# A change to a kernel

A Trainium2 kernel in Tile for eight cores. Each change is traced through the code before it is run; then its result is given, and at the end why.

## The inputs

From the reference program:

~~~python
D_MODEL = 1024
BATCH = 1
SEQ = 1024
DEPTH = 1
CHUNK = 64
EPS = 1e-6
CONV_CH = D_MODEL
CONV_WIDTH = 31
SGU_CH = D_MODEL
SGU_GROUPS = 8
SGU_GROUP_CH = SGU_CH // SGU_GROUPS
SGU_BLOCK = 128
IN_WIDTH = 2 * CONV_CH + 2 * SGU_CH + 2 * D_MODEL
PEER_HEADS = 8
PEER_N_KEYS = 128
PEER_N_EXPERTS = PEER_N_KEYS * PEER_N_KEYS
PEER_TOPK = 16
PEER_D_KEY = 256
PEER_D_HALF = PEER_D_KEY // 2
PEER_TOKEN_BLOCK = 128
kernel_name = "hybrid_conv_sgu_peer_adaln_block"
_drawn_inputs = setup_float32
def setup_float32(seed: int = 0) -> dict:
    key = jax.random.key(0)
    ks = jax.random.split(key, 24)
    f32 = jnp.float32
    L, D = DEPTH, D_MODEL
    def nrm(k, shape, scale):
        return jax.random.normal(k, shape, f32) * scale
    return {
        "x": nrm(ks[0], (BATCH, SEQ, D), 1.0),
        "c": nrm(ks[1], (BATCH, D), 1.0),
        "w_ada": nrm(ks[2], (L, D, 6 * D), 0.5 * D ** -0.5),
        "b_ada": nrm(ks[3], (L, 6 * D), 0.01),
        "g_norm1": 1.0 + nrm(ks[4], (L, D), 0.02),
        "w_in": nrm(ks[5], (L, D, IN_WIDTH), D ** -0.5),
        "conv_dw_w": nrm(ks[6], (L, CONV_WIDTH, CONV_CH), CONV_WIDTH ** -0.5),
        "conv_dw_b": nrm(ks[7], (L, CONV_CH), 0.01),
        "conv_ln_g": 1.0 + nrm(ks[8], (L, CONV_CH), 0.02),
        "conv_ln_b": nrm(ks[9], (L, CONV_CH), 0.01),
        "w_conv_out": nrm(ks[10], (L, CONV_CH, D), CONV_CH ** -0.5),
        "sgu_ln_g": 1.0 + nrm(ks[11], (L, SGU_CH), 0.02),
        "sgu_ln_b": nrm(ks[12], (L, SGU_CH), 0.01),
        "w_spatial": nrm(ks[13], (L, SGU_GROUPS, SGU_BLOCK, SGU_BLOCK), SGU_BLOCK ** -0.5),
        "b_spatial": 1.0 + nrm(ks[14], (L, SGU_GROUPS, SGU_BLOCK), 0.02),
        "w_sgu_out": nrm(ks[15], (L, SGU_CH, D), SGU_CH ** -0.5),
        "w_out": nrm(ks[16], (L, D, D), D ** -0.5),
        "g_norm2": 1.0 + nrm(ks[17], (L, D), 0.02),
        "w_query": nrm(ks[18], (L, D, PEER_HEADS * PEER_D_KEY), D ** -0.5),
        "sub_keys": nrm(ks[19], (L, PEER_HEADS, 2, PEER_N_KEYS, PEER_D_HALF), PEER_D_HALF ** -0.5),
        "expert_u": nrm(ks[20], (L, PEER_N_EXPERTS, D), D ** -0.5),
        "expert_v": nrm(ks[21], (L, PEER_N_EXPERTS, D), 1.0),
        "g_final": 1.0 + nrm(ks[22], (D,), 0.02),
    }
def setup_float32(seed=0):
    import zlib
    import numpy as np
    out = dict(_drawn_inputs(seed))
    spreads = {}
    factors = {'g_norm1': 3.98,
     'conv_dw_b': 64.0,
     'conv_ln_g': 200.0,
     'conv_ln_b': 200.0,
     'sgu_ln_g': 99.017,
     'sgu_ln_b': 200.0,
     'b_spatial': 85.835,
     'g_final': 22.046,
     'g_norm2': 46.895}
    for name, (base, spread) in spreads.items():
        noise = np.random.default_rng([zlib.crc32(name.encode()), seed]).standard_normal(out[name].shape)
        drawn = base * np.exp(spread * noise) if base else spread * noise
        out[name] = jnp.asarray(drawn.astype(out[name].dtype))
    for name, factor in factors.items():
        out[name] = (out[name] * factor).astype(out[name].dtype)
    return out
def setup_inputs():
    return {k: jnp.asarray(v).astype(jnp.bfloat16) for k, v in setup_float32(0).items()}
~~~

## The kernel

This version passes the check below. Parts that the changes do not touch are left out, as marked.

~~~python
from concourse import mybir
import concourse.bass as bass
from concourse.masks import make_identity
from concourse.kernels.custom_comms.mesh import tile_mesh_einops_device
BF = mybir.dt.bfloat16
F32 = mybir.dt.float32
U32 = mybir.dt.uint32
ALU = mybir.AluOpType
ACT = mybir.ActivationFunctionType
AX = mybir.AxisListType
EIGHT = ("core_a", "core_b", "hbm")
GROUPS = [list(range(8))]
EPS = 1e-6
DVE_TAPS = 19
ND = 96
NS = 32
STEPS = 32
PT = 32
GT = 7
GS = 9
SPANS = ((0, 32, 0), (32, 32, 32), (64, 16, 96), (80, 16, 0), (96, 32, 64))
def input_shard_spec():
    return {
        "w_ada": (None, None, EIGHT),
        "b_ada": (None, EIGHT),
        "conv_dw_w": (None, None, EIGHT),
        "conv_dw_b": (None, EIGHT),
    }
def kernel(tc, ins, outs):
    nc = tc.nc
    V, S, T = nc.vector, nc.scalar, nc.tensor
    pid = nc.sync.partition_id()
    def a2a(out, in_, pattern):
        tile_mesh_einops_device(tc, out, in_, rearrange=pattern, replica_groups=GROUPS)
    def gather(out, in_, pattern):
        tile_mesh_einops_device(tc, out, in_, repeat=pattern, replica_groups=GROUPS)
    with tc.sbuf_pool(name="sb", bufs=1) as pool, tc.psum_pool(name="ps", bufs=1) as pp, \
            tc.manual_schedule(engines={mybir.EngineType.PE, mybir.EngineType.SP, mybir.EngineType.DVE, mybir.EngineType.Activation, mybir.EngineType.Pool}):
        def t2(shape, dtype=BF, name="t2"):
            return pool.tile(shape, dtype, name=name, tag="t2k", bufs=8)
        def t4(shape, dtype=F32, name="t4"):
            return pool.tile(shape, dtype, name=name, tag="t4k", bufs=4)
        def mm(shape, dtype=F32, name="mm"):
            return pp.tile(shape, dtype, name=name, tag="mm", bufs=6)
        def sm(shape, dtype=F32, name="sm"):
            return pp.tile(shape, dtype, name=name, tag="sm", bufs=2)
        def keep(shape, dtype, name):
            return pool.tile(shape, dtype, name=name)
# ... lines 49 to 60 left out
        def rsqrt(out, in_, scale=1.0):
            n, f = out.shape
            V.tensor_scalar(out=out, in0=in_, scalar1=scale, scalar2=EPS, op0=ALU.mult, op1=ALU.add)
            nc.gpsimd.tensor_tensor(out=out, in0=out, in1=mhalf[0:n, 0:f], op=ALU.pow)
# ... lines 65 to 67 left out
        DEP = mybir.DependencyInfo(mybir.DependencyClass.Sync, mybir.DependencyReason.DATA)
        def load(out, in_, after=None):
            d = nc.sync.dma_start(out=out, in_=in_)
            if after is not None:
                tc.add_manual_dep(d.ins, after.ins.name, DEP, reason="keep the exchange's path free")
            if len(issued) >= 4:
                tc.add_manual_dep(d.ins, issued[-4].ins.name, DEP, reason="pace the loads")
            issued.append(d)
        def rows(eng, tile_, dst, ap, n):
            eng.dma_start(out=tile_[dst:dst + n, :], in_=ap.rearrange("o (r c) -> (o r) c", c=128))
        rows(nc.sync, cr, 0, ins["c"][:, :], 8)
        rows(S, cr, 8, ins["b_ada"][:, :], 6)
        rows(S, cr, 14, ins["g_norm1"][:, :], 8)
        xt = pool.tile([128, 8, 1024], BF, name="xt", tag="s16a")
        for i in range(4):
            nc.sync.dma_start(out=xt[:, i, :], in_=ins["x"][0, i * 128:(i + 1) * 128, :])
        wada = pool.tile([128, 8, 768], BF, name="wada", tag="wada")
        wav = ins["w_ada"][0].rearrange("(k p) c -> p k c", p=128)
        for q in range(4):
            nc.sync.dma_start(out=wada[:, 2 * q:2 * q + 2, :], in_=wav[:, 2 * q:2 * q + 2, :])
        win = pool.tile([128, 6, 8, 128], BF, name="win", tag="gr0")
        wiv = ins["w_in"][0].rearrange("(k p) (s g c) -> p s k g c", p=128, s=6, g=8)
        def load_win(s_, eng_load):
            eng_load(win[:, s_], wiv[:, s_, :, bass.ds(pid, 1), :].rearrange("p k o c -> p k (o c)"))
        for s_ in (1, 0):
            load_win(s_, lambda o, i: nc.sync.dma_start(out=o, in_=i))
        nc.sync.dma_start(out=vr[0:31, :], in_=ins["conv_dw_w"][0])
        rows(nc.sync, vr, 31, ins["conv_dw_b"][:, :], 1)
        rows(nc.sync, vr, 32, ins["conv_ln_g"][:, :], 8)
        rows(nc.sync, vr, 40, ins["conv_ln_b"][:, :], 8)
        rows(nc.sync, vr, 48, ins["g_norm2"][:, :], 8)
        nc.sync.dma_start(out=vr[56:64, :], in_=ins["g_final"].rearrange("(r c) -> r c", c=128))
        UT = pool.tile([128, 8, 2048], BF, name="UT", tag="s32u")
        sgu = pool.tile([128, 6, 1024], BF, name="sgu", tag="s32q")
        wsr, gB, bB, bsB, xo, dr_ = (sgu[:, i, :] for i in range(6))
        wsr = wsr.rearrange("p (g j) -> p g j", g=8)
        dr = dr_.rearrange("p (g j) -> p g j", g=8)
        cps = sm([128, 22], BF, name="cps")
        T.transpose(cps[:], cr[0:22, :], ident[0:22, 0:22])
        vc = keep([128, 22], F32, "vc")
        V.tensor_copy(vc[:], cps[:])
        th = keep([128, 8], F32, "thc")
        S.activation(out=th[:], in_=vc[:, 0:8], func=ACT.Tanh, scale=0.5)
        cs = keep([128, 8], F32, "cs")
        V.scalar_tensor_tensor(out=cs[:], in0=th[:], scalar=1.0, in1=vc[:, 0:8], op0=ALU.add, op1=ALU.mult)
        c2 = keep([128, 8, 2], BF, "c2")
        V.tensor_scalar(out=c2[:, :, 0], in0=cs[:], scalar1=0.5, scalar2=None, op0=ALU.mult)
        V.scalar_tensor_tensor(out=c2[:, :, 1], in0=cs[:], scalar=0.5, in1=c2[:, :, 0], op0=ALU.mult, op1=ALU.subtract)
        ssq = keep([128, 8], F32, "ssq")
        rr = keep([128, 8], F32, "rr")
        def stats(hf):
            for i in range(4 * hf, 4 * hf + 4):
                junk = UT[:, i, 0:1024]
                if i % 2 == 0:
                    S.activation(out=junk, in_=xt[:, i, :], func=ACT.Square, accum_out=ssq[:, i:i + 1])
                else:
                    V.scalar_tensor_tensor(out=junk, in0=xt[:, i, :], scalar=1.0, in1=xt[:, i, :],
                                           op0=ALU.mult, op1=ALU.mult, accum_out=ssq[:, i:i + 1])
            cl = slice(4 * hf, 4 * hf + 4)
            rsqrt(rr[:, cl], ssq[:, cl], 1.0 / 1024)
        def diag(hf):
            for i in range(4 * hf, 4 * hf + 4):
                if i % 2:
                    S.activation(out=dr[:, i, :], in_=ident[:], func=ACT.Copy, scale=rr[:, i:i + 1])
                else:
                    V.tensor_scalar(out=dr[:, i, :], in0=ident[:], scalar1=rr[:, i:i + 1], scalar2=None, op0=ALU.mult)
        nT = pool.tile([128, 8, 1024], BF, name="nT", tag="s16b")
        def xhat_mm(hf, k):
            ps = mm([128, 512], name="xps")
            for i in range(4):
                T.matmul(ps[:, i * 128:(i + 1) * 128], lhsT=xt[:, 4 * hf + i, k * 128:(k + 1) * 128],
                         rhs=dr[:, 4 * hf + i, :], start=True, stop=True)
            return ps
        def xhat_out(hf, k, ps):
            dst = nT[:, k, hf * 512:(hf + 1) * 512]
            if k % 2 == 0:
                S.activation(out=dst, in_=ps[:], func=ACT.Identity, scale=sc1[:, k:k + 1], bias=modT[:, k:k + 1])
            else:
                V.tensor_scalar(out=dst, in0=ps[:], scalar1=sc1[:, k:k + 1], scalar2=modT[:, k:k + 1],
                                op0=ALU.mult, op1=ALU.add)
        stats(0)
# ... lines 149 to 151 left out
        for g, ks in ((0, range(6)), (1, range(6, 8))):
            for j in range(6):
                for k in ks:
                    T.matmul(mps[:, g, j, :], lhsT=wada[:, k, j * 128:(j + 1) * 128], rhs=c2[:, k, :],
                             start=(k == ks[0]), stop=(k == ks[-1]))
        modl = keep([128, 6], F32, "modl")
        V.tensor_reduce(out=modl[:], in_=mps[:].rearrange("p g j h -> p j g h"), axis=AX.XY, op=ALU.add)
        modb = keep([128, 6], F32, "modb")
        V.tensor_tensor(out=modb[:], in0=modl[:], in1=vc[:, 8:14], op=ALU.add)
# ... lines 161 to 173 left out
        uring = pool.tile([128, 6, 1024], BF, name="uring", tag="wada")
        uraw = []
        euv = ins["expert_u"].rearrange("o (r i p) d -> (o r) i p d", r=8, p=128)
        def load_u(n):
            for i in range(len(uraw), min(len(uraw) + n, done_u[0] + 6, 16)):
                u_ = uring[:, i % 6, :]
                load(u_, euv[bass.ds(pid, 1), i].rearrange("o p d -> (o p) d"))
                uraw.append(u_)
        done_u = [0]
        def u_transposes(n, pick=lambda i: True):
            for i in range(done_u[0], min(done_u[0] + n, 16)):
                load_u(i + 1 - len(uraw) if i >= len(uraw) else 0)
                ps = sm([128, 8, 128], BF, name="ups")
                for k in range(8):
                    T.transpose(ps[:, k, :], uraw[i][:, k * 128:(k + 1) * 128], ident[:])
                if pick(i):
                    S.activation(out=UT[:, :, i * 128:(i + 1) * 128], in_=ps[:], func=ACT.Copy)
                else:
                    V.tensor_copy(UT[:, :, i * 128:(i + 1) * 128], ps[:])
                done_u[0] += 1
                load_u(1)
        load_u(6)
        wcs = pool.tile([128, 2, 8, 1024], BF, name="wcs", tag="s32w")
# ... lines 197 to 201 left out
        V.scalar_tensor_tensor(out=sc1[:], in0=modT[:, 8:16], scalar=1.0, in1=vc[:, 14:22], op0=ALU.add, op1=ALU.mult)
# ... lines 203 to 206 left out
        def pT(s_, hf):
            ps = mm([128, 512], name="pps")
            for k in range(8):
                T.matmul(ps[:], lhsT=win[:, s_, k, :], rhs=nT[:, k, hf * 512:(hf + 1) * 512], start=(k == 0), stop=(k == 7))
            return ps
        def zhalf(hf):
            pg = pT(1, hf)
            tg = t2([128, 512], F32, name="tg")
            S.activation(out=tg[:], in_=pg[:], func=ACT.Tanh, scale=0.5)
            pv = pT(0, hf)
            V.scalar_tensor_tensor(out=zp[:, 30 + hf * 512:30 + (hf + 1) * 512], in0=tg[:], scalar=1.0, in1=pv[:],
                                   op0=ALU.add, op1=ALU.mult)
        acc = t4([128, 1024], F32, name="acc")
        first = 31 - DVE_TAPS
        def dve_taps(pairs):
            for hf, k in pairs:
                ah = acc[:, hf * 512:(hf + 1) * 512]
                src = zp[:, k + hf * 512:k + hf * 512 + 512]
                if k == first:
                    V.tensor_scalar(out=ah, in0=src, scalar1=dwh[:, k:k + 1], scalar2=dwb, op0=ALU.mult, op1=ALU.add)
                else:
                    V.scalar_tensor_tensor(out=ah, in0=src, scalar=dwh[:, k:k + 1], in1=ah, op0=ALU.mult, op1=ALU.add)
        for k in range(6):
# ... lines 230 to 233 left out
        T.transpose(vps[:], vr[0:64, :], ident[0:64, 0:64])
        vt = keep([128, 64], F32, "vt")
        V.tensor_copy(vt[:], vps[:])
        dwh = keep([128, 31], F32, "dwh")
        V.tensor_scalar(out=dwh[:], in0=vt[:, 0:31], scalar1=0.5, scalar2=None, op0=ALU.mult)
        dwb, lng, lnb, gn2, gfin = vt[:, 31:32], vt[:, 32:40], vt[:, 40:48], vt[:, 48:56], vt[:, 56:64]
        stats(1)
        diag(1)
        zhalf(0)
        for k in range(8):
            xhat_out(1, k, xhat_mm(1, k))
        V.tensor_scalar(out=g1h[:], in0=modT[:, 16:24], scalar1=0.5, scalar2=None, op0=ALU.mult)
        V.scalar_tensor_tensor(out=sc2[:], in0=modT[:, 32:40], scalar=1.0, in1=gn2, op0=ALU.add, op1=ALU.mult)
        dve_taps([(0, k) for k in range(first, first + 4)])
        zhalf(1)
        dg = keep([128, first, 128], BF, "dg")
        vs = t2([128, 8, 128], name="vs")
        for q in range(2):
            ps = mm([128, 4, 128], name="vps_")
            for i in range(4):
                for k in range(8):
                    T.matmul(ps[:, i, :], lhsT=nT[:, k, (4 * q + i) * 128:(4 * q + i + 1) * 128], rhs=win[:, 3, k, :],
                             start=(k == 0), stop=(k == 7))
            S.activation(out=vs[:, 4 * q:4 * q + 4, :], in_=ps[:], func=ACT.Copy)
            for k in range(q * first // 2, (q + 1) * first // 2):
                S.activation(out=dg[:, k, :], in_=ident[:], func=ACT.Copy, scale=dwh[:, k:k + 1])
        nc.gpsimd.memset(wsr[0:64, :, 64:128], 0.0)
        vrx = t2([128, 8, 128], name="vrx")
        a2a(vrx[:], vs[:], "R p S f -> S p R f")
        us = t2([128, 8, 128], name="us")
        for hf in range(2):
            ps = pT(2, hf)
            S.activation(out=us[:].rearrange("p a b -> p (a b)")[:, hf * 512:(hf + 1) * 512], in_=ps[:], func=ACT.Copy)
        ur = t2([128, 8, 128], name="ur")
        a2a(ur[:], us[:], "R p S f -> S p R f")
        def conv_mm(hf):
            ps = mm([128, 512], name="cps")
            for k in range(first):
                T.matmul(ps[:], lhsT=dg[:, k, :], rhs=zp[:, k + hf * 512:k + hf * 512 + 512], start=(k == 0), stop=(k == first - 1))
            return ps
        zs = t2([128, 8, 128], name="zs")
        def conv_out(hf, ps):
            V.tensor_tensor(out=zs[:].rearrange("p a b -> p (a b)")[:, hf * 512:(hf + 1) * 512], in0=ps[:],
                            in1=acc[:, hf * 512:(hf + 1) * 512], op=ALU.add)
        h0 = [(0, k) for k in range(first + 4, 31)]
        h1 = [(1, k) for k in range(first, 31)]
        both = [x for pr in zip(h0, h1) for x in pr]
        dve_taps(both[:14])
        c0 = conv_mm(0)
        vflat = vrx[:].rearrange("p a b -> p (a b)")
        st6 = keep([128, 2, 6], F32, "st6")
# ... lines 285 to 287 left out
        V.bn_aggr(out=mv[:], in_=st6[:])
        vrs = keep([128, 1], F32, "vrs")
        rsqrt(vrs[:], mv[:, 1:2])
        dve_taps(both[14:])
        conv_out(0, c0)
        vh = t2([128, 1024], name="vh")
        V.tensor_scalar(out=vh[:], in0=vflat, scalar1=mv[:, 0:1], scalar2=vrs[:], op0=ALU.subtract, op1=ALU.mult)
        V.tensor_tensor(out=vh[:], in0=vh[:], in1=gB, op=ALU.mult)
        vl = t2([128, 1024], name="vl")
        V.tensor_tensor(out=vl[:], in0=vh[:], in1=bB, op=ALU.add)
# ... lines 298 to 300 left out
        wsT = t2([128, 8, 128], name="wsT")
        S.activation(out=wsT[:], in_=wps[:], func=ACT.Copy)
        xps = sm([128, 8, 128], BF, name="xops")
        for k in range(8):
            T.transpose(xps[:, k, :], xo[:, k * 128:(k + 1) * 128], ident[:])
        xoT = t2([128, 8, 128], name="xoT")
        S.activation(out=xoT[:], in_=xps[:], func=ACT.Copy)
        c1 = conv_mm(1)
        dve_taps(h1[len(h0):])
        conv_out(1, c1)
        zr = t2([128, 8, 128], name="zr")
        gs_ = pool.tile([128, 8, 2, 128], BF, name="gs_", tag="t4k", bufs=4)
        for s_ in (4, 5):
            for hf in range(2):
                ps = pT(s_, hf)
                S.activation(out=gs_[:, 4 * hf:4 * hf + 4, s_ - 4, :], in_=ps[:].rearrange("p (a b) -> p a b", a=4),
                             func=ACT.Tanh, scale=0.5)
            if s_ == 4:
                for q in range(8):
                    load(wcs[:, 1, q:q + 1], wsv[:, q:q + 1])
                u_transposes(7)
        gr = pool.tile([128, 8, 2, 128], BF, name="gr", tag="t4k", bufs=4)
        a2a(zr[:], zs[:], "R p S f -> S p R f")
        a2a(gr[:].rearrange("p r s f -> p r (s f)"), gs_[:].rearrange("p r s f -> p r (s f)"), "R p S f -> S p R f")
        for q in range(8):
            load(wcs[:, 0, q:q + 1], wcv[:, q:q + 1])
# ... lines 327 to 338 left out
        u_transposes(3)
        zsq = S.activation(out=zq[:, 0:4, :], in_=zr[:, 0:4, :], func=ACT.Square)
        V.tensor_tensor(out=zq[:, 4:8, :], in0=zr[:, 4:8, :], in1=zr[:, 4:8, :], op=ALU.mult)
        load_u(6)
        wo = pool.tile([128, 8, 1024], BF, name="wo", tag="s16a")
# ... lines 344 to 348 left out
        wq = pool.tile([128, 8, 2048], BF, name="wq", tag="s32q")
# ... lines 350 to 358 left out
        V.scalar_tensor_tensor(out=var[:], in0=mu[:, 0:1], scalar=-1.0, in1=mu[:, 0:1], op0=ALU.mult, op1=ALU.mult)
        V.tensor_tensor(out=var[:], in0=var[:], in1=mu[:, 1:2], op=ALU.add)
        V.tensor_scalar(out=var[:], in0=var[:], scalar1=0.0, scalar2=None, op0=ALU.max)
# ... lines 362 to 364 left out
        V.tensor_scalar(out=dz[:, 0, :], in0=identf[:], scalar1=mu[:, 0:1], scalar2=rs[:], op0=ALU.mult, op1=ALU.mult)
        V.tensor_scalar(out=dz[:, 1, :], in0=identf[:], scalar1=rs[:], scalar2=None, op0=ALU.mult)
        mb = t4([128, 8, 128], F32, name="mb")
        def proj(q, w, src):
            ps = mm([128, 4, 128], name="prj")
            for i in range(4):
                for k in range(8):
                    T.matmul(ps[:, i, :], lhsT=w[:, k, (4 * q + i) * 128:(4 * q + i + 1) * 128], rhs=src[:, k, :],
                             start=(k == 0), stop=(k == 7))
            return ps
# ... lines 375 to 419 left out
        V.tensor_scalar(out=dn[:], in0=identf[:], scalar1=r2[:], scalar2=None, op0=ALU.mult)
        skT = t4([128, 16, 128], BF, name="skT")
        def sk_transposes(q):
            ps = sm([128, 8, 128], BF, name="skps")
            for i in range(8):
                T.transpose(ps[:, i, :], skr[:, 8 * q + i, :], ident[:])
            return ps
        sk0 = sk_transposes(0)
        S.activation(out=skT[:, 0:8, :], in_=sk0[:], func=ACT.Copy)
# ... lines 429 to 443 left out
        n2a = pool.tile([128, 8, 8, ND], BF, name="n2a", tag="s16b")
# ... lines 445 to 447 left out
        key = pool.tile([128, 16, 128], U32, name="key", tag="s16a")
# ... lines 449 to 463 left out
        topk = pool.tile([128, 2400], U32, name="topk", tag="gr0")
        used = [0]
        def carve(a, b, dtype):
            n = a * b
            ap = topk[:, used[0]:used[0] + n]
            used[0] += n
            if dtype != U32:
                ap = ap.bitcast(dtype)
            return ap.rearrange("p (a b) -> p a b", a=a)
# ... lines 473 to 485 left out
        Vt = pool.tile([128, 16, 1024], BF, name="Vt", tag="s32q")
# ... lines 487 to 489 left out
        ga_ = pool.tile([128, 16384], BF, name="ga_", tag="s32w")
        ga = ga_[:, 0:16 * 8 * ND].rearrange("p (i r t) -> p i r t", i=16, r=8)
        def phase_a(st):
            i, th_ = divmod(st, 2)
            ps = mm([128, 4, ND], name="aps")
            for k in range(8):
                T.matmul(ps[:], lhsT=UT[:, k, i * 128:(i + 1) * 128], rhs=n2a[:, 4 * th_:4 * th_ + 4, k, 0:ND],
                         start=(k == 0), stop=(k == 7))
            S.activation(out=ga[:, i, 4 * th_:4 * th_ + 4, :], in_=ps[:], func=ACT.Gelu_apprx_tanh)
        phase_a(0)
        scores(3, pend)
        n2r = t2([128, 8, 128], name="n2r")
        for st in range(1, GT):
            phase_a(st)
            if st in (2, 3):
                ps = mm([128, 4, 128], name="nrp")
                for i in range(4):
                    T.matmul(ps[:, i, :], lhsT=n2x[:, 4 * (st - 2) + i].rearrange("p j t -> p (j t)"), rhs=ident[:], start=True, stop=True)
                S.activation(out=n2r[:, 4 * (st - 2):4 * (st - 2) + 4, :], in_=ps[:], func=ACT.Copy)
        tvu = tv.bitcast(U32)
        ix = carve(16, 16, U32)
        V.tensor_scalar(out=ix, in0=tvu, scalar1=127, scalar2=None, op0=ALU.bitwise_and)
        val = carve(16, 16, U32)
        V.tensor_scalar(out=val, in0=tvu, scalar1=0xFFFFFF80, scalar2=None, op0=ALU.bitwise_and)
        ixh = carve(8, 16, U32)
        ixv = ix.rearrange("p (h two) j -> p h two j", two=2)
        valv = val.bitcast(F32).rearrange("p (h two) j -> p h two j", two=2)
        V.tensor_scalar(out=ixh, in0=ixv[:, :, 0, :], scalar1=7, scalar2=None, op0=ALU.logical_shift_left)
        cand = carve(8, 50, F32)
        ce = carve(8, 50, U32)
        def candidates(out, first_, second, op):
            off = 0
            for a, nb in ((0, 16), (1, 8), (2, 5), (3, 4), (4, 3)):
                V.tensor_tensor(out=out[:, :, off:off + nb], in0=first_[:, :, a:a + 1].to_broadcast([128, 8, nb]),
                                in1=second[:, :, 0:nb], op=op)
                off += nb
            for a in (5, 6, 7):
                V.tensor_tensor(out=out[:, :, off:off + 2], in0=first_[:, :, a:a + 1].to_broadcast([128, 8, 2]),
                                in1=second[:, :, 0:2], op=op)
                off += 2
            V.tensor_tensor(out=out[:, :, off:off + 8], in0=first_[:, :, 8:16],
                            in1=second[:, :, 0:1].to_broadcast([128, 8, 8]), op=op)
        candidates(cand, valv[:, :, 0, :], valv[:, :, 1, :], ALU.add)
        candidates(ce, ixh, ixv[:, :, 1, :], ALU.bitwise_or)
        m1 = keep([128, 8], F32, "m1")
        V.tensor_scalar(out=m1[:], in0=cand[:, :, 0], scalar1=1.0, scalar2=None, op0=ALU.add)
        V.tensor_tensor(out=cand, in0=cand, in1=m1[:].unsqueeze(2).to_broadcast([128, 8, 50]), op=ALU.subtract)
        V.scalar_tensor_tensor(out=ce, in0=cand.bitcast(U32), scalar=0xFFFFC000, in1=ce,
                               op0=ALU.bitwise_and, op1=ALU.bitwise_or)
# ... lines 539 to 547 left out
        d2 = carve(8, 16, U32)
        V.tensor_scalar(out=d2, in0=kvu, scalar1=0xFFFFC000, scalar2=None, op0=ALU.bitwise_and)
        e1 = carve(8, 16, U32)
        V.tensor_scalar(out=e1, in0=kvu, scalar1=0x3F80, scalar2=7, op0=ALU.bitwise_and, op1=ALU.logical_shift_right)
        e2 = carve(8, 16, U32)
        V.tensor_scalar(out=e2, in0=kvu, scalar1=127, scalar2=None, op0=ALU.bitwise_and)
        trio = keep([128, 3, 128], BF, "trio")
        V.tensor_copy(trio[:, 0, :], e1.rearrange("p h j -> p (h j)"))
        V.tensor_copy(trio[:, 1, :], e2.rearrange("p h j -> p (h j)"))
        ex = carve(8, 16, F32)
        S.activation(out=ex, in_=d2.bitcast(F32), func=ACT.Exp, bias=1.0)
        esum = keep([128, 8], F32, "esum")
        V.tensor_reduce(out=esum[:], in_=ex, axis=AX.X, op=ALU.add)
        einv = keep([128, 8], F32, "einv")
        V.reciprocal(einv[:], esum[:])
        V.tensor_tensor(out=trio[:, 2, :].rearrange("p (h j) -> p h j", h=8), in0=ex,
                        in1=einv[:].unsqueeze(2).to_broadcast([128, 8, 16]), op=ALU.mult)
        pick = t2([128, 4, 128], name="pick")
        nc.gpsimd.memset(pick[:], 0.0)
        for j in range(4):
            nc.gpsimd.tensor_copy(pick[:, j, j * NS:(j + 1) * NS], ident[:, ND:128])
        sel = keep([128, NS], BF, "sel")
        nc.gpsimd.tensor_copy(sel[:], ident[:, 0:NS])
        for j in range(1, 4):
            nc.gpsimd.tensor_tensor(out=sel[:], in0=sel[:], in1=ident[:, j * NS:(j + 1) * NS], op=ALU.add)
        iot = t2([128, 128, 8], name="iot")
        nc.gpsimd.iota(iot[:], pattern=[[1, 128], [0, 8]], base=0, channel_multiplier=0, allow_small_or_imprecise_dtypes=True)
        for st in range(GT, GS):
            phase_a(st)
        tps = sm([128, 3, 128], BF, name="tps")
        for i in range(3):
            T.transpose(tps[:, i, :], trio[:, i, :], ident[:])
        triT = keep([128, 3, 128], BF, "triT")
        sxp = mm([128, 3, STEPS], name="sxp")
        for j in range(4):
            T.matmul(sxp[:], lhsT=pick[:, j, :], rhs=trio[:].rearrange("p r (s j) -> p r s j", j=4)[:, :, :, j],
                     start=(j == 0), stop=(j == 3))
        sx = keep([128, 3, STEPS], F32, "sx")
        V.tensor_copy(sx[:], sxp[:])
        sidx = keep([128, STEPS], U32, "sidx")
        V.scalar_tensor_tensor(out=sidx[:], in0=sx[:, 0, :], scalar=128.0, in1=sx[:, 1, :], op0=ALU.mult, op1=ALU.add)
        V.tensor_copy(triT[:], tps[:])
        gt_early = pool.tile([128, 2, 8, 16, PT], BF, name="gt_early", tag="gr0")
        Gr, Gsend = [gt_early[:, 0], gt_early[:, 1], ga_[:, 16 * 8 * ND:].rearrange("p (r i t) -> p r i t", r=8, i=16)], []
        def send_g(p, dst):
            a2a(dst.rearrange("p r i t -> p r (i t)"), Gsend[p][:].rearrange("p (s i) t -> p s (i t)", s=8), "R p S f -> S p R f")
        def one_hots(ch):
            t0 = ch * 8
            oa = t2([128, 128, 8], name="oa")
            ob = t2([128, 128, 8], name="ob")
            def bc(r):
                return triT[:, r, t0:t0 + 8].unsqueeze(1).to_broadcast([128, 128, 8])
            V.tensor_tensor(out=oa[:], in0=iot[:], in1=bc(0), op=ALU.is_equal)
            V.tensor_tensor(out=ob[:], in0=iot[:], in1=bc(1), op=ALU.is_equal)
            V.tensor_tensor(out=ob[:], in0=ob[:], in1=bc(2), op=ALU.mult)
            return oa, ob
        def gate_chunk(ch, oa, ob):
            p, c0 = divmod(ch, PT // 8)
            if c0 == 0:
                Gsend.append(pool.tile([128, 128, PT], BF, name="Gs", tag="s16a" if p % 2 else "wada"))
            for q in range(2):
                ps = mm([128, 4, 128], name="gps")
                for t in range(4):
                    T.matmul(ps[:, t, :], lhsT=ob[:, :, q * 4 + t], rhs=oa[:, :, q * 4 + t], start=True, stop=True)
                l0 = c0 * 8 + q * 4
                S.activation(out=Gsend[p][:, :, l0:l0 + 4], in_=ps[:].rearrange("p t j -> p j t"), func=ACT.Copy)
            if c0 == PT // 8 - 1:
                send_g(p, Gr[p])
        def gate_mult(p, i):
            t0, n, _ = SPANS[p]
            V.tensor_tensor(out=ga[:, i, :, t0:t0 + n], in0=ga[:, i, :, t0:t0 + n],
                            in1=Gr[t0 // PT][:, :, i, t0 % PT:t0 % PT + n], op=ALU.mult)
        def fetch(dst, table, st):
            nc.gpsimd.indirect_dma_start(out=dst, out_offset=None, in_=ins[table][0],
                                         in_offset=bass.IndirectOffsetOnAxis(ap=sidx[:, st:st + 1], axis=0))
        urows, nxt = {}, [0, 0, 0]
        dots = keep([128, STEPS], F32, "dots")
        hs = keep([128, STEPS], F32, "hs")
        hsel = keep([128, STEPS, NS], BF, "hsel")
        def fetch_u(n):
            for st in range(nxt[0], min(nxt[0] + n, STEPS)):
                if st % 2 == 0:
                    t_ = t4([128, 2, 1024], BF, name="urow")
                    urows[st], urows[st + 1] = t_[:, 0], t_[:, 1]
                fetch(urows[st], "expert_u", st)
                nxt[0] += 1
        def dot(n):
            for st in range(nxt[1], min(nxt[1] + n, STEPS)):
                r_ = urows.pop(st)
                V.tensor_tensor(out=r_, in0=r_, in1=n2r[:].rearrange("p k c -> p (k c)"), op=ALU.mult)
                S.activation(out=r_, in_=r_, func=ACT.Copy, accum_out=dots[:, st:st + 1])
                nxt[1] += 1
                if st % 4 == 3:
                    g = slice(st - 3, st + 1)
                    S.activation(out=hs[:, g], in_=dots[:, g], func=ACT.Gelu_apprx_tanh)
                    V.tensor_tensor(out=hs[:, g], in0=hs[:, g], in1=sx[:, 2, g], op=ALU.mult)
                    V.tensor_tensor(out=hsel[:, g, :], in0=sel[:].unsqueeze(1).to_broadcast([128, 4, NS]),
                                    in1=hs[:, g].unsqueeze(2).to_broadcast([128, 4, NS]), op=ALU.mult)
                if st % 2:
                    fetch_u(2)
        def vslot(st):
            return vslots[st % 18]
        def fetch_v(n):
            for st in range(nxt[2], min(nxt[2] + n, STEPS)):
                fetch(vslot(st), "expert_v", st)
                nxt[2] += 1
        NCH = ND // 8
        fetch_u(8)
        oh = {}
        for ch in range(2):
            oh[ch] = one_hots(ch)
        vslots = []
        chunk_at = {GS + 2 + ch * 20 // 12: ch for ch in range(NCH)}
        mults = list(range(16))
        for st in range(GS, 32):
            phase_a(st)
            if st in chunk_at:
                ch = chunk_at[st]
                gate_chunk(ch, *oh.pop(ch))
                if ch + 2 < NCH:
                    oh[ch + 2] = one_hots(ch + 2)
                if ch == 2 * PT // 8 - 1:
                    vbuf = pool.tile([128, 8, 1024], BF, name="vbuf", tag="s16a")
                    vslots += [vbuf[:, i, :] for i in range(8)]
            if st >= GS + 2 and st % 5:
                dot(1)
            if st > 24:
                fetch_v(1)
            if st > 19:
                while mults and mults[0] <= st // 2 - 2 and len(mults) > 2 * (31 - st):
                    gate_mult(0, mults.pop(0))
        for i in mults:
            gate_mult(0, i)
        post = pool.tile([128, 16384], BF, name="post", tag="s32u")
        vslots += [post[:, 6144 + i * 1024:7168 + i * 1024] for i in range(10)]
        yx = sm([128, 8, NS], name="yx")
        def sparse_v(c):
            if c == 0:
                T.matmul(yx[:], lhsT=zero[:], rhs=Vt[:, 0, 0:8 * NS], start=True, stop=False, skip_group_check=True)
            for st in range(4 * c, 4 * c + 4):
                for k in range(8):
                    T.matmul(yx[:, k, :], lhsT=vslot(st)[:, k * 128:(k + 1) * 128], rhs=hsel[:, st, :],
                             start=False, stop=(st == STEPS - 1), skip_group_check=True)
        fin_state = {}
        fin_all = pool.tile([128, 1024], BF, name="fin_all")
        fa_all = pool.tile([128, 8, 1024], BF, name="fa_all", tag="s16b")
        def ysend(p, k0, nk):
            t0, n, _ = SPANS[p]
            o = t0 * 64 + k0 * 8 * n
            return post[:, o:o + nk * 8 * n].rearrange("p (s k t) -> p s k t", s=8, k=nk)
        def residual(p, src, ks):
            t0, n, _ = SPANS[p]
            nk = ks.stop - ks.start
            bc = [128, nk, n]
            if p not in fin_state:
                fin_state[p] = (pool.tile([128, 8, PT], BF, name="hg", bufs=2)[:, :, 0:n], pool.tile([128, 8, PT], BF, name="fq", bufs=2)[:, :, 0:n])
            hg, fq = fin_state[p]
            xs = t2([128, 512], F32, name="xs")[:, 0:nk * n].rearrange("p (k t) -> p k t", k=nk)
            if src is None:
                yr = t4([128, 2048], BF, name="yr")[:, 0:8 * nk * n].rearrange("p (r k t) -> p r k t", r=8, k=nk)
                a2a(yr.rearrange("p r k t -> p r (k t)"), ysend(p, ks.start, nk).rearrange("p s k t -> p s (k t)"), "R p S f -> S p R f")
                V.tensor_reduce(out=xs, in_=yr.rearrange("p r k t -> p k t r"), axis=AX.X, op=ALU.add)
                src = xs
            V.tensor_tensor(out=xs, in0=src, in1=modT[:, 40 + ks.start:40 + ks.stop].unsqueeze(2).to_broadcast(bc), op=ALU.mult)
            V.tensor_tensor(out=xs, in0=xs, in1=hT[:, ks, t0:t0 + n], op=ALU.add)
            S.activation(out=fq[:, ks, :], in_=xs, func=ACT.Square)
            V.tensor_tensor(out=hg[:, ks, :], in0=xs, in1=gfin[:, ks].unsqueeze(2).to_broadcast(bc), op=ALU.mult)
        def norm(p):
            hg, fq = fin_state[p]
            n = SPANS[p][1]
            fps = mm([n, 1], name="fps")
            for k in range(8):
                T.matmul(fps[:], lhsT=fq[:, k, :], rhs=ones[:, 0:1], start=(k == 0), stop=(k == 7))
            fs = pool.tile([PT, 1], F32, name="fs", bufs=2)[0:n]
            V.tensor_copy(fs, fps[:])
            fr = pool.tile([PT, 1], F32, name="fr", bufs=2)[0:n]
            rsqrt(fr, fs)
            ops_ = sm([n, 8, 128], BF, name="ops_")
            for k in range(8):
                T.transpose(ops_[:, k, :], hg[:, k, :], ident[:])
            fin_state[p] = (ops_, fr)
        def finish(p):
            ops_, fr = fin_state[p]
            t0, n, base = SPANS[p]
            fin, fa = fin_all[base:base + n], fa_all[base:base + n]
            V.tensor_scalar(out=fin[:, 0:640], in0=ops_[:, 0:5, :].rearrange("p k d -> p (k d)"), scalar1=fr, scalar2=None, op0=ALU.mult)
            S.activation(out=fin[:, 640:1024], in_=ops_[:, 5:8, :].rearrange("p k d -> p (k d)"), func=ACT.Copy, scale=fr)
            gather(fa, fin, "R p f -> S p R f")
            nc.sync.dma_start(out=outs[0][0].rearrange("(r t) d -> t r d", r=8)[t0:t0 + n], in_=fa)
        def v_step(p, k):
            t0, n, _ = SPANS[p]
            last = p == 3
            ps = mm([128, 8, n], name="yps")
            for i in range(16):
                T.matmul(ps[:], lhsT=Vt[:, i, k * 128:(k + 1) * 128], rhs=ga[:, i, :, t0:t0 + n], start=(i == 0), stop=(i == 15))
            nk = 4 if last else 8
            k0 = k // nk * nk
            S.activation(out=ysend(p, k0, nk)[:, :, k - k0, :], in_=ps[:], func=ACT.Copy)
            if p < 3:
                gate_mult(p + 1, 2 * k)
                gate_mult(p + 1, 2 * k + 1)
            if k == k0 + nk - 1:
                residual(p, None, slice(k0, k0 + nk))
        def chunk(c):
            sparse_v(c)
            if c < 4:
                fetch_v(4)
        for k in range(8):
            v_step(0, k)
            dot(2 if k < 4 else 1)
            if k < 5:
                fetch_v(2)
            if k == 6:
                chunk(0)
        for k in range(8):
            v_step(1, k)
            if k < 4:
                dot(2)
            if k == 2:
                norm(0)
            if k == 3:
                finish(0)
            if k % 2:
                chunk(1 + k // 2)
        for k in range(8):
            v_step(2, k)
            if k == 4:
                norm(1)
            if k == 5:
                finish(1)
            if k in (1, 4, 6):
                chunk(5 + (1, 4, 6).index(k))
        residual(4, yx[:], slice(0, 8))
        for k in range(8):
            v_step(3, k)
            if k == 2:
                norm(4)
                finish(4)
            if k == 5:
                norm(2)
                finish(2)
        norm(3)
        finish(3)
~~~

## The check

Each version is built for the chip and then run in the instruction-level simulator with its race detector on. The run must end, and the outputs must be finite and agree with the reference within bounds. A version can fail by a data race, a semaphore race, a deadlock, NaN or inf, wrong values, a read of memory that it has not written, or a refusal by the build. The simulator fills memory that was never written with NaN and refuses most reads of bytes that still belong to an earlier tile. Tile gives a tile its slot at its first write; tiles of one tag take their slots in the order in which the code first writes them, while other ready work may be reordered; a deadlock over slots is found when the kernel is built.

## Change 1, to the kernel above

~~~diff
--- before.py
+++ after.py
@@ -15,10 +15,10 @@
 ND = 96
 NS = 32
 STEPS = 32
-PT = 32
+PT = 48
 GT = 7
-GS = 9
-SPANS = ((0, 32, 0), (32, 32, 32), (64, 16, 96), (80, 16, 0), (96, 32, 64))
+GS = 10
+SPANS = ((0, 32, 0), (32, 48, 64), (80, 16, 0), (96, 32, 32))
 def input_shard_spec():
     return {
         "w_ada": (None, None, EIGHT),
@@ -98,7 +98,7 @@
         rows(nc.sync, vr, 48, ins["g_norm2"][:, :], 8)
         nc.sync.dma_start(out=vr[56:64, :], in_=ins["g_final"].rearrange("(r c) -> r c", c=128))
         UT = pool.tile([128, 8, 2048], BF, name="UT", tag="s32u")
-        sgu = pool.tile([128, 6, 1024], BF, name="sgu", tag="s32q")
+        sgu = pool.tile([128, 8, 1024], BF, name="sgu", tag="s32q")
         wsr, gB, bB, bsB, xo, dr_ = (sgu[:, i, :] for i in range(6))
         wsr = wsr.rearrange("p (g j) -> p g j", g=8)
         dr = dr_.rearrange("p (g j) -> p g j", g=8)
@@ -246,7 +246,7 @@
         V.scalar_tensor_tensor(out=sc2[:], in0=modT[:, 32:40], scalar=1.0, in1=gn2, op0=ALU.add, op1=ALU.mult)
         dve_taps([(0, k) for k in range(first, first + 4)])
         zhalf(1)
-        dg = keep([128, first, 128], BF, "dg")
+        dg = sgu[:, 6:8, :].rearrange("p a b -> p (a b)")[:, 0:first * 128].rearrange("p (k c) -> p k c", k=first)
         vs = t2([128, 8, 128], name="vs")
         for q in range(2):
             ps = mm([128, 4, 128], name="vps_")
@@ -587,10 +587,15 @@
         sidx = keep([128, STEPS], U32, "sidx")
         V.scalar_tensor_tensor(out=sidx[:], in0=sx[:, 0, :], scalar=128.0, in1=sx[:, 1, :], op0=ALU.mult, op1=ALU.add)
         V.tensor_copy(triT[:], tps[:])
-        gt_early = pool.tile([128, 2, 8, 16, PT], BF, name="gt_early", tag="gr0")
-        Gr, Gsend = [gt_early[:, 0], gt_early[:, 1], ga_[:, 16 * 8 * ND:].rearrange("p (r i t) -> p r i t", r=8, i=16)], []
+        gt_early = pool.tile([128, 8192], BF, name="gt_early", tag="gr0")
+        chunk_span = [p for p in range(3) for _ in range(SPANS[p][1] // 8)]
+        def gate_view(ap, p):
+            return ap.rearrange("p (r i t) -> p r i t", r=8, i=16)
+        Gr = [gate_view(ga_[:, 16 * 8 * ND:], 0), gate_view(gt_early[:, 0:6144], 1), gate_view(gt_early[:, 6144:], 2)]
+        Gsend = []
+        gv = pool.tile([128, 8, 1024], BF, name="gv", tag="s16a")
         def send_g(p, dst):
-            a2a(dst.rearrange("p r i t -> p r (i t)"), Gsend[p][:].rearrange("p (s i) t -> p s (i t)", s=8), "R p S f -> S p R f")
+            a2a(dst.rearrange("p r i t -> p r (i t)"), Gsend[p].rearrange("p (s i) t -> p s (i t)", s=8), "R p S f -> S p R f")
         def one_hots(ch):
             t0 = ch * 8
             oa = t2([128, 128, 8], name="oa")
@@ -602,21 +607,27 @@
             V.tensor_tensor(out=ob[:], in0=ob[:], in1=bc(2), op=ALU.mult)
             return oa, ob
         def gate_chunk(ch, oa, ob):
-            p, c0 = divmod(ch, PT // 8)
+            p = chunk_span[ch]
+            t0, n, _ = SPANS[p]
+            c0 = ch - t0 // 8
             if c0 == 0:
-                Gsend.append(pool.tile([128, 128, PT], BF, name="Gs", tag="s16a" if p % 2 else "wada"))
+                if p == 1:
+                    gw = pool.tile([128, 128, n], BF, name="gw", tag="wada")
+                    Gsend.append(gw[:])
+                else:
+                    Gsend.append(gv[:, 2 * p:2 * p + n // 8, :].rearrange("p a b -> p (a b)").rearrange("p (j t) -> p j t", t=n))
             for q in range(2):
                 ps = mm([128, 4, 128], name="gps")
                 for t in range(4):
                     T.matmul(ps[:, t, :], lhsT=ob[:, :, q * 4 + t], rhs=oa[:, :, q * 4 + t], start=True, stop=True)
                 l0 = c0 * 8 + q * 4
                 S.activation(out=Gsend[p][:, :, l0:l0 + 4], in_=ps[:].rearrange("p t j -> p j t"), func=ACT.Copy)
-            if c0 == PT // 8 - 1:
+            if c0 == n // 8 - 1:
                 send_g(p, Gr[p])
         def gate_mult(p, i):
             t0, n, _ = SPANS[p]
             V.tensor_tensor(out=ga[:, i, :, t0:t0 + n], in0=ga[:, i, :, t0:t0 + n],
-                            in1=Gr[t0 // PT][:, :, i, t0 % PT:t0 % PT + n], op=ALU.mult)
+                            in1=Gr[p][:, :, i, :], op=ALU.mult)
         def fetch(dst, table, st):
             nc.gpsimd.indirect_dma_start(out=dst, out_offset=None, in_=ins[table][0],
                                          in_offset=bass.IndirectOffsetOnAxis(ap=sidx[:, st:st + 1], axis=0))
@@ -631,22 +642,32 @@
                     urows[st], urows[st + 1] = t_[:, 0], t_[:, 1]
                 fetch(urows[st], "expert_u", st)
                 nxt[0] += 1
-        def dot(n):
+        hdone = [0]
+        def dot(n, by_dve=False):
             for st in range(nxt[1], min(nxt[1] + n, STEPS)):
                 r_ = urows.pop(st)
-                V.tensor_tensor(out=r_, in0=r_, in1=n2r[:].rearrange("p k c -> p (k c)"), op=ALU.mult)
-                S.activation(out=r_, in_=r_, func=ACT.Copy, accum_out=dots[:, st:st + 1])
+                if by_dve:
+                    V.scalar_tensor_tensor(out=r_, in0=r_, scalar=1.0, in1=n2r[:].rearrange("p k c -> p (k c)"),
+                                           op0=ALU.mult, op1=ALU.mult, accum_out=dots[:, st:st + 1])
+                else:
+                    V.tensor_tensor(out=r_, in0=r_, in1=n2r[:].rearrange("p k c -> p (k c)"), op=ALU.mult)
+                    S.activation(out=r_, in_=r_, func=ACT.Copy, accum_out=dots[:, st:st + 1])
                 nxt[1] += 1
-                if st % 4 == 3:
-                    g = slice(st - 3, st + 1)
-                    S.activation(out=hs[:, g], in_=dots[:, g], func=ACT.Gelu_apprx_tanh)
-                    V.tensor_tensor(out=hs[:, g], in0=hs[:, g], in1=sx[:, 2, g], op=ALU.mult)
-                    V.tensor_tensor(out=hsel[:, g, :], in0=sel[:].unsqueeze(1).to_broadcast([128, 4, NS]),
-                                    in1=hs[:, g].unsqueeze(2).to_broadcast([128, 4, NS]), op=ALU.mult)
                 if st % 2:
                     fetch_u(2)
+                if st % 4 == 1:
+                    weigh(st // 4)
+        def weigh(groups):
+            if groups > hdone[0]:
+                g = slice(4 * hdone[0], 4 * groups)
+                n = g.stop - g.start
+                hdone[0] = groups
+                S.activation(out=hs[:, g], in_=dots[:, g], func=ACT.Gelu_apprx_tanh)
+                V.tensor_tensor(out=hs[:, g], in0=hs[:, g], in1=sx[:, 2, g], op=ALU.mult)
+                V.tensor_tensor(out=hsel[:, g, :], in0=sel[:].unsqueeze(1).to_broadcast([128, n, NS]),
+                                in1=hs[:, g].unsqueeze(2).to_broadcast([128, n, NS]), op=ALU.mult)
         def vslot(st):
-            return vslots[st % 18]
+            return vslots[st % 24]
         def fetch_v(n):
             for st in range(nxt[2], min(nxt[2] + n, STEPS)):
                 fetch(vslot(st), "expert_v", st)
@@ -666,12 +687,16 @@
                 gate_chunk(ch, *oh.pop(ch))
                 if ch + 2 < NCH:
                     oh[ch + 2] = one_hots(ch + 2)
-                if ch == 2 * PT // 8 - 1:
-                    vbuf = pool.tile([128, 8, 1024], BF, name="vbuf", tag="s16a")
-                    vslots += [vbuf[:, i, :] for i in range(8)]
-            if st >= GS + 2 and st % 5:
-                dot(1)
-            if st > 24:
+                if ch == 3:
+                    vslots += [gv[:, i, :] for i in (6, 7, 0, 1, 2, 3)]
+                if ch == 9:
+                    vbuf2 = pool.tile([128, 6, 1024], BF, name="vbuf2", tag="wada")
+                    vslots += [vbuf2[:, i, :] for i in range(6)]
+                if ch == 11:
+                    vslots += [gv[:, i, :] for i in (4, 5)]
+            if st >= GS + 2 and st % 7:
+                dot(1, st % 3 == 0)
+            if (19 < st < 26) or st > 27:
                 fetch_v(1)
             if st > 19:
                 while mults and mults[0] <= st // 2 - 2 and len(mults) > 2 * (31 - st):
@@ -734,57 +759,45 @@
             S.activation(out=fin[:, 640:1024], in_=ops_[:, 5:8, :].rearrange("p k d -> p (k d)"), func=ACT.Copy, scale=fr)
             gather(fa, fin, "R p f -> S p R f")
             nc.sync.dma_start(out=outs[0][0].rearrange("(r t) d -> t r d", r=8)[t0:t0 + n], in_=fa)
-        def v_step(p, k):
+        def v_step(p, k, nk):
             t0, n, _ = SPANS[p]
-            last = p == 3
             ps = mm([128, 8, n], name="yps")
             for i in range(16):
                 T.matmul(ps[:], lhsT=Vt[:, i, k * 128:(k + 1) * 128], rhs=ga[:, i, :, t0:t0 + n], start=(i == 0), stop=(i == 15))
-            nk = 4 if last else 8
-            k0 = k // nk * nk
-            S.activation(out=ysend(p, k0, nk)[:, :, k - k0, :], in_=ps[:], func=ACT.Copy)
-            if p < 3:
+            S.activation(out=ysend(p, k // nk * nk, nk)[:, :, k % nk, :], in_=ps[:], func=ACT.Copy)
+            if p < 2:
                 gate_mult(p + 1, 2 * k)
                 gate_mult(p + 1, 2 * k + 1)
-            if k == k0 + nk - 1:
-                residual(p, None, slice(k0, k0 + nk))
-        def chunk(c):
-            sparse_v(c)
-            if c < 4:
-                fetch_v(4)
         for k in range(8):
-            v_step(0, k)
-            dot(2 if k < 4 else 1)
-            if k < 5:
-                fetch_v(2)
+            v_step(0, k, 8)
+            dot(2, k % 2 == 0)
+            fetch_v(1)
+            if k in (5, 7):
+                sparse_v((k - 5) // 2)
+        weigh(STEPS // 4)
+        for k in range(8):
+            v_step(1, k, 4)
+            if k == 0:
+                residual(0, None, slice(0, 8))
+            if k in (1, 2, 4, 5, 6, 7):
+                sparse_v((1, 2, 4, 5, 6, 7).index(k) + 2)
+            fetch_v((3, 3, 3, 3, 2, 2, 2, 2)[k])
+            if k == 3:
+                norm(0)
+                residual(1, None, slice(0, 4))
+            if k == 4:
+                finish(0)
+        residual(1, None, slice(4, 8))
+        residual(3, yx[:], slice(0, 8))
+        for k in range(8):
+            v_step(2, k, 4)
+            if k == 3:
+                norm(3)
+                finish(3)
+                residual(2, None, slice(0, 4))
             if k == 6:
-                chunk(0)
-        for k in range(8):
-            v_step(1, k)
-            if k < 4:
-                dot(2)
-            if k == 2:
-                norm(0)
-            if k == 3:
-                finish(0)
-            if k % 2:
-                chunk(1 + k // 2)
-        for k in range(8):
-            v_step(2, k)
-            if k == 4:
                 norm(1)
-            if k == 5:
                 finish(1)
-            if k in (1, 4, 6):
-                chunk(5 + (1, 4, 6).index(k))
-        residual(4, yx[:], slice(0, 8))
-        for k in range(8):
-            v_step(3, k)
-            if k == 2:
-                norm(4)
-                finish(4)
-            if k == 5:
-                norm(2)
-                finish(2)
-        norm(3)
-        finish(3)
+        residual(2, None, slice(4, 8))
+        norm(2)
+        finish(2)
~~~

### Trace

1. The diff, in order.
- `PT` 48, `GS` 10, four `SPANS`: hg, fq, fs, fr sizes, the phase split, the output partition bases.
- `sgu` grows to 8 rows (tag s32q) and `dg` becomes a view of rows 6 and 7.
- `gt_early` is flat; `Gr` gets three views; `gv` (tag s16a) holds sends 0 and 2 and V rows; `gw` (tag wada) holds send 1.
- `gate_chunk` and `gate_mult` index by span.
- `dot` gains a DVE form; `weigh` lags behind it.
- V ring goes from 18 to 24 slots, with `vbuf2` in wada.
- The tail loops are reordered, with `nk` passed to `v_step`.

2. Does `dg` fit, and does anything else own it? `first` = 31-19 = 12, so 12*128 = 1536 elements of the 2048 in rows 6 and 7. The unpacking loop takes rows 0 to 5 only. Two loops of six copies write k = 0..5 and 6..11 before `conv_mm(0)` reads. `wq` has the same tag and is first written after `conv_mm(1)`, so its slot waits for those reads. `sgu` is 16384 bytes and `wq` 32768, so the tag does not grow. Dropping the old `dg` frees 3072 bytes; hg and fq add 4*256 = 1024. Space shrinks.

3. Do the spans cover the gates? `chunk_span` is four 0s, six 1s, two 2s: 12 chunks, equal to `NCH`. `Gr[0]` is `ga_[:, 12288:]`, 4096 = 8*16*32 elements. `Gr[1]` is 6144 = 8*16*48 and `Gr[2]` is 2048 = 8*16*16, which together fill 8192. `ga` uses only the first 12288 elements of `ga_`, so the incoming exchange does not meet phase_a's writes.

4. Are the send buffers wholly written before they are sent? Chunk 0: p=0, c0=0, `gv[:, 0:4]` viewed as 128 by 32; chunk 3 writes l0 = 24 and 28, then sends. Chunk 4: p=1, t0=32, c0=0; chunk 9: c0=5, l0 = 40 and 44, completing 48 columns. Chunk 10: p=2, `gv[:, 4:6]`, 128 by 16; chunk 11 writes 8 and 12. All bytes go out written. `gw` is 12288 bytes, exactly the wada size.

5. Does a V fetch land on a send not yet made, or index past the list? `chunk_at` starts at 12: chunks 3, 9, 11 fall on st 17, 27, 30. After 17 the list has six entries (gv rows 6, 7, 0..3). Fetches at st 20..25 use entries 0..5. At 27 `vbuf2` adds six; 28, 29 use 6 and 7, while 30 and 31 use 8 and 9. At 30 gv rows 4 and 5 are added, giving 14. The fetch call follows the chunk code in the same trip. Row 0 is fetched after `send_g(0)` in program order, and both touch tile `gv`, so the write-after-read is tracked. `vbuf2` waits for the release of `gw`, whose last reader is `send_g(1)`. Rows 4 and 5 wait for `send_g(2)`.

6. Is the ring reused too early? `post` adds ten, making 24. Loop 0 fetches rows 10..17; the first post entry is row 14. Loop 1 fetches 18..20, 21..23, 24..26, 27..29, then 30 and 31. Rows 24..27 reuse entries 0..3, read by `sparse_v(0)` in loop 0 at k=5; rows 28..31 reuse 4..7, read by `sparse_v(1)` at k=7. Chunks 2..7 run at k = 1, 2, 4, 5, 6, 7: chunk 2 needs row 11 (fetched in loop 0), chunk 3 row 15, chunk 4 row 19, chunk 5 row 23, chunk 6 row 27, chunk 7 row 31. Each fetch is earlier in the code than its reader, and none waits for a later matmul.

7. Does every `hsel` column get written? Dots at st 12..31 skip 14, 21, 28: 17 dots. Loop 0 offers 16 more, capped at 32. `weigh` runs at dot 5 for columns 0..3, a middle trip at dot 17 for 12..15, at dot 29 for 24..27, and the explicit `weigh(8)` takes 28..31 before loop 1. `sparse_v(1)` at k=7 needs columns 4..7, long done. U rows: eight fetched at first, two more per odd dot, so dot 23 fetches 30 and 31; four t4 slots suffice because each pair is read before its slot is refilled.

8. Is the DVE dot legal? Both inputs are SBUF from partition 0, output exactly in place, `accum_out` in float32; `stats` uses the same operand kinds. The Trainium skill's Vector page puts the hang on inputs starting in different quadrants; here they share one.

9. Do the post regions collide? p=0: 0..2048. p=1: 32*64 = 2048, halves of 1536, ending 5120. p=2: 80*64 = 5120, halves of 512, ending 6144, where the V entries start. `residual` passes the same k0 and nk as `v_step`. `yr` peaks at 2048 elements and `xs` at 256.

10. Can the two hg/fq slots deadlock? First writes come as spans 0, 1, 3, 2. Span 3 needs span 0 released, which `norm(0)` does earlier. At span 2's first half, span 1 is still unread by `norm(1)`, but `norm(3)` has already read span 3, so two tiles are live. If the slot were span 1's instead, PE would need yps for k=4, 5, 6 plus fps: four mm banks of six, and an sm bank already freed by `finish(0)` or `residual(3, yx)`. No cycle shows either way. sm holds `yx` and one `ops_` at a time until `residual(3)`.

11. Shapes at the end: yps is 8*48*4 = 1536 bytes, inside one 2 KiB bank, and 384 columns respects the PSUM page's limit of 512. Span 1 writes partitions 64..111, span 3 32..63, span 2 0..15 over span 0's finished rows, through tracked tiles. `fin_all` and `fa_all` stay inside 128. The output slices 0..32, 32..80, 80..96, 96..128 cover every row once.

12. `gate_mult(1, i)` runs in loop 0 for all sixteen i, and `gate_mult(2, i)` in loop 1, each before the loop that reads it. `key` holds s16a before `gv`; its readers are partly left out (scores), but the carved top-k work that depends on them precedes chunk 0.

13. No fault was found. The riskiest new access is the V fetch into gv rows 0..3 behind the exchange that sends them; it closes because `send_g(p, Gr[p])` precedes it on the same tile. Remaining doubt is slot rotation and unseen uses. The forecast is a pass.

Verdict before the run: it passes the check (chance of passing: 82 in 100).

### Result

The version passed the check.

## Why change 1 passed

A near version deadlocked:

~~~text
concourse.bass_interp.DeadlockException: Deadlock detected!
Tile aps_2278 (needed by I-2279, InstMatmult from kernel.py::496) is waiting for a slot of tag 'mm' of pool 'ps' (bufs=6); all of that tag's slots are held by aps_2223, aps_2237, gps_2209, gps_2215, gps_2247, gps_2253.
Tile Gs_2208 (needed by I-2214, InstActivation from kernel.py::619) is waiting for a slot of tag 't4k' of pool 'sb' (bufs=4); all of that tag's slots are held by urow_1977, urow_2061, urow_2119, urow_2183.
If the tiles on a line above must be live at the same time, raise bufs= for their tag or give some of them another tag.
[cut]
~~~

From that version to this one:

~~~diff
--- before.py
+++ after.py
@@ -594,6 +594,7 @@
         Gr = [gate_view(ga_[:, 16 * 8 * ND:], 0), gate_view(gt_early[:, 0:6144], 1), gate_view(gt_early[:, 6144:], 2)]
         Gsend = []
+        gv = pool.tile([128, 8, 1024], BF, name="gv", tag="s16a")
         def send_g(p, dst):
-            a2a(dst.rearrange("p r i t -> p r (i t)"), Gsend[p][:].rearrange("p (s i) t -> p s (i t)", s=8), "R p S f -> S p R f")
+            a2a(dst.rearrange("p r i t -> p r (i t)"), Gsend[p].rearrange("p (s i) t -> p s (i t)", s=8), "R p S f -> S p R f")
         def one_hots(ch):
             t0 = ch * 8
@@ -611,5 +612,9 @@
             c0 = ch - t0 // 8
             if c0 == 0:
-                Gsend.append(pool.tile([128, 128, n], BF, name="Gs", tag=("s16a", "wada", "t4k")[p], bufs=(1, 1, 4)[p]))
+                if p == 1:
+                    gw = pool.tile([128, 128, n], BF, name="gw", tag="wada")
+                    Gsend.append(gw[:])
+                else:
+                    Gsend.append(gv[:, 2 * p:2 * p + n // 8, :].rearrange("p a b -> p (a b)").rearrange("p (j t) -> p j t", t=n))
             for q in range(2):
                 ps = mm([128, 4, 128], name="gps")
@@ -684,12 +689,13 @@
                     oh[ch + 2] = one_hots(ch + 2)
                 if ch == 3:
-                    vbuf = pool.tile([128, 8, 1024], BF, name="vbuf", tag="s16a")
-                    vslots += [vbuf[:, i, :] for i in range(8)]
+                    vslots += [gv[:, i, :] for i in (6, 7, 0, 1, 2, 3)]
                 if ch == 9:
                     vbuf2 = pool.tile([128, 6, 1024], BF, name="vbuf2", tag="wada")
                     vslots += [vbuf2[:, i, :] for i in range(6)]
+                if ch == 11:
+                    vslots += [gv[:, i, :] for i in (4, 5)]
             if st >= GS + 2 and st % 7:
                 dot(1, st % 3 == 0)
-            if (19 < st < 28) or st > 29:
+            if (19 < st < 26) or st > 27:
                 fetch_v(1)
             if st > 19:
@@ -765,5 +771,5 @@
         for k in range(8):
             v_step(0, k, 8)
-            dot(2 if k % 4 < 3 else 1, k % 2 == 0)
+            dot(2, k % 2 == 0)
             fetch_v(1)
             if k in (5, 7):
~~~

The easiest place to break was the buffer for send 2. In the near version its `Gs` tile took tag `t4k`, the tag of `urow`.

Its first write comes with chunk 10 at st 28. By then the dots of st 12 to 27, less 14 and 21, are 14: seven pairs used. `fetch_u(8)` and seven `fetch_u(2)` calls have filled 22 rows, or eleven pairs, so four pairs live. They are the four `urow` tiles in the message.

The next release needs both rows of a pair dotted, at st 29 and 30, and the dot of st 29 ends in a ScalarE activation later in the code. I-2214, the activation writing `Gs_2208`, cannot start, and four `gps` and two `aps` tiles then hold all six `mm` slots against I-2279. That the later ScalarE work stands behind I-2214 follows from the manual schedule; the message names only the two waits.

Here sends 0 and 2 are slices of `gv`, so chunk 10 asks for no slot of `t4k`. V rows reuse `gv` rows 0 to 3 only after `send_g(0)` and rows 4 and 5 only after `send_g(2)`.

The near version also ran 17 + 14 = 31 dots, one short of 32 before `weigh(STEPS // 4)` (not run). `dot(2, k % 2 == 0)` covers 32. That count is from the code alone; the message does not report it.

On a chip. No chip run of this version is shown, and a pass in the simulator leaves that open.

The trace in hindsight. The forecast was right. Steps 4 and 5 decided it: they place sends 0 and 2 inside `gv` and order the V rows behind them; step 7 counts the `urow` pairs and the 32 dots.

The trace did not state that four `urow` pairs are always live at chunk 10, which is what makes a fifth `t4k` tile fatal. It also did not name `uring` as the earlier holder of the slot that `gw` takes; its readers come much earlier. Step 12 rested partly on left-out lines for the readers of `key`. The pass settles the doubts about slot rotation and the two `hg` and `fq` buffers.

To carry over. When a new buffer joins a tag that already serves a prefetch ring, count the tiles live at its first write, and check whether the work that frees one comes later on an engine that this write already blocks.
